# A change to a kernel

A Trainium2 kernel in raw Bass. Each change is traced through the code before it is run; then its result is given, and at the end why.

## The inputs

From the reference program:

~~~python
D_MODEL = 1024
BATCH = 1
SEQ = 128
DEPTH = 4
DEC_BATCH = 1
DEC_SEQ = 256
PAST_LEN = 128
GRID_W = 64
N_MIXERS = 3
N_GMLP_LAYERS = (DEPTH + 2) // 3
N_SSD_LAYERS = (DEPTH + 1) // 3
N_HGRN_LAYERS = DEPTH // 3
ALPHA = (2.0 * DEPTH) ** 0.25
BETA = (8.0 * DEPTH) ** -0.25
LN_EPS = 1e-5
GMLP_CHUNK = 128
GMLP_WIDTH = 2 * D_MODEL
GMLP_GROUPS = 8
GMLP_GROUP_DIM = GMLP_WIDTH // GMLP_GROUPS
SSD_INNER = 2 * D_MODEL
SSD_HEADDIM = 64
SSD_HEADS = SSD_INNER // SSD_HEADDIM
SSD_GROUPS = 4
SSD_STATE = 128
SSD_CONV = 3
SSD_CHUNK = 128
SSD_CONV_DIM = SSD_INNER + 2 * SSD_GROUPS * SSD_STATE
SSD_IN_DIM = SSD_INNER + SSD_CONV_DIM + 2 * SSD_HEADS
HGRN_HEADS = 8
HGRN_KDIM = 128
HGRN_VDIM = D_MODEL // HGRN_HEADS
HGRN_KW = HGRN_HEADS * HGRN_KDIM
HGRN_VW = HGRN_HEADS * HGRN_VDIM
HGRN_CHUNK = 64
HGRN_IN_DIM = 3 * HGRN_KW + 2 * HGRN_VW
N_EXPERTS = 16
N_EXPERT_GROUPS = 4
EXPERTS_PER_GROUP = N_EXPERTS // N_EXPERT_GROUPS
TOP_K = 2
D_EXPERT = 256
~~~

The reference program's inputs, by name, type and shape:

~~~text
x_prompt: float32 [1, 128, 1024]
x_sample: float32 [1, 256, 1024]
state_ssd: float32 [1, 1, 2, 32, 64, 128]
state_hgrn: float32 [1, 1, 2, 8, 128, 128]
c: float32 [1, 1024]
c_ctx: float32 [1024]
w_mod: float32 [4, 1024, 6144]
b_mod: float32 [4, 6144]
ln_g: float32 [4, 2, 1024]
ln_b: float32 [4, 2, 1024]
gmlp_w_in: float32 [2, 1024, 4096]
gmlp_ln_g: float32 [2, 2048]
gmlp_ln_b: float32 [2, 2048]
gmlp_w_s: float32 [2, 8, 128, 128]
gmlp_b_s: float32 [2, 8, 128]
gmlp_w_out: float32 [2, 2048, 1024]
ssd_w_in: float32 [1, 1024, 5184]
ssd_conv_w: float32 [1, 3, 3072]
ssd_conv_b: float32 [1, 3072]
ssd_dt_bias: float32 [1, 2, 32]
ssd_a_log: float32 [1, 2, 32]
ssd_d_skip: float32 [1, 32]
ssd_norm_g: float32 [1, 2048]
ssd_w_out: float32 [1, 2048, 1024]
hgrn_w_in: float32 [1, 1024, 5120]
hgrn_lb_logits: float32 [4, 2, 1024]
hgrn_norm_g: float32 [1, 128]
hgrn_w_out: float32 [1, 1024, 1024]
moe_w_router: float32 [1024, 16]
moe_b_router: float32 [16]
moe_w_gu: float32 [4, 16, 1024, 512]
moe_w_down: float32 [4, 16, 256, 1024]
~~~

## The kernel

This version passes the check below. Parts that the changes do not touch are left out, as marked.

~~~python
import math
from contextlib import ExitStack
import concourse.bass as bass
import numpy as np
from concourse import mybir
F32 = mybir.dt.float32
F32R = mybir.dt.float32r
U32 = mybir.dt.uint32
I32 = mybir.dt.int32
BF16 = mybir.dt.bfloat16
ALU = mybir.AluOpType
ACT = mybir.ActivationFunctionType
AX = mybir.AxisListType
P = 128
D = 1024
KD = D // P
# ... lines 17 to 23 left out
GW = 2 * D
# ... lines 25 to 32 left out
SUB = 1024
RAW = 4
RING = 8
SPL = 4
# ... lines 37 to 43 stand in the diff
COLS = [("bmod", DEPTH * 48), ("lng", DEPTH * 16), ("lnb", DEPTH * 16), ("glng", 32), ("glnb", 32),
        ("convw", 72), ("convb", 24), ("dskip", 16), ("sng", 16), ("lbl", 64), ("hng", 1), ("cond", 16),
        ("dtb", 64), ("alog", 64), ("brout", 16), ("gkey", NG), ("ekey", NE)]
COL, _at = {}, 0
# ... lines 48 to 51 left out
def moe_mods(l):
    n = MODC - 2 * MOD_GROUP
    return {j * STEPS // n: j for j in range(n)} if l + 1 < DEPTH else {}
def moe_order(l):
    mods, order = moe_mods(l), []
    for s in range(STEPS):
        order += [("A", s), ("B", s)] + ([("M", mods[s])] if s in mods else []) + ([("D", s - 1)] if s else [])
    return order + [("D", STEPS - 1)]
def stream_plan():
    places, rows, wide = {}, [], []
    def part(name, n, k=KD, w=False):
        for _ in range(n):
# ... lines 64 to 70 stand in the diff
        if kind == "gmlp":
            for c in range(8):
                part(("mod", 0), 0 if l else V_MODS[c], 0)
                part((l, "v"), 1)
            part((l, "u"), 8)
        elif kind == "ssd":
            part((l, "dt"), 1); part((l, "xs"), 12); part((l, "z"), 8)
        else:
            part((l, "q"), 4)
            for c in range(8):
                part(("mod", l), 1 if c < MOD_GROUP else 0, 0)
                part((l, "f"), 1)
            part((l, "i"), 4); part((l, "g"), 4)
            outs, k = 4, KD
        for c in range(outs):
            for owner, _ in out_mods(l, c, outs):
                part(("mod", owner), 1, 0)
            part((l, "out"), 1, k)
        for what, _ in moe_order(l):
            part(("mod", l + 1) if what == "M" else (l, what), 1, 0 if what == "M" else -1, True)
    return places, rows, ring_slots(wide)
def ring_slots(wide):
    slots, fills, before, held, count, narrow, i = [], [], [], {}, [0] * RING, 0, 0
# ... lines 94 to 106 left out
def out_mods(l, c, outs):
    todo = ([(l, MODC - MOD_GROUP + j) for j in range(MOD_GROUP)] if l % 3 < 2 else []) + \
           ([(l + 1, j) for j in range(MOD_GROUP)] if l + 1 < DEPTH else [])
# ... lines 110 to 117 left out
def trunk(nc, A, O):
    places, chunk_rows, (slot_of, fill_of, held_before) = stream_plan()
    NCHUNK = len(chunk_rows)
    NSUB = 2 * NCHUNK
    order_of = [s for s in range(NSUB) if chunk_rows[s // 2] > 0]
    nth = [0]
# ... lines 124 to 129 stand in the diff
    with ctx:
        def sem(name):
            return ctx.enter_context(nc.semaphore(name))
        place = [0]
        limit = 53200 * 4
# ... lines 135 to 144 left out
        ring = at("ring", [P, RING, 2 * SUB], F32, place[0])
# ... lines 146 to 155 left out
        ident = fixed("ident", [P, P])
# ... lines 157 to 159 left out
        cond = fixed("cond_s", [P, KD, 2])
# ... lines 161 to 163 left out
        def ar(name, shape, dt=F32, kb=0.0):
            return at(name, shape, dt, AR + int(kb * KB))
# ... lines 166 to 174 left out
        AR = place[0]
        sq = ar("ln_sq", [P, KD, T], F32, 0)
        h32 = ar("h32", [P, KD, T], F32, 12)
# ... lines 178 to 183 stand in the diff
        gws = ar("gws", [P, 8, P], F32, 72)
        gu = ar("gu", [P, 4, T], F32, 76)
        gat = ar("gat", [P, T], F32, 82)
# ... lines 187 to 194 left out
        thi = at("thi", [P, NT, D], F32R, hoff)
        tlo = at("tlo", [P, NT, D], F32R, hoff + 4 * KD * T)
        iota = ar("iota", [P, NW * P], F32, 36)
        ohi = ar("ohi", [P, NW, D], F32R, 0)
        olo = ar("olo", [P, NW, D], F32R, 24)
# ... lines 200 to 248 left out
        hv = ar("hv", [P, NT, D], F32, 60)
# ... lines 250 to 264 left out
        hon = ar("hon", [P, 2, T], F32, 80)
        hsq = ar("hsq", [P, 2, T], F32, 84)
        ps = ctx.enter_context(nc.psum_tensor("ps", [P, 8, 512], F32))
        def bank(b):
# ... lines 269 to 275 stand in the diff
            group_ready rank_done slot_ready spread_ready gid_ready cw_ready cws_done cws_ready dslot_ready srow_done srow_ready
            gather_done xg_ready moe_used sg_ready hid_ready hidt_done hidt_ready ohi_ready olo_ready back_ready moe_done
            dve_step act_step pool_step out_done ssd_in gstat_done gstd_done dt_act dt_vec acs_done
            stage_ready conv_ready xbc_ready xpose_done xpose_read cb_done cb_read s0_in
# ... lines 280 to 284 left out
        S = {n: sem(n) for n in names}
# ... lines 286 to 289 left out
        def _(sp):
            def load(c, src):
                p = held_before[c]
                if p is None:
                    if slot_of[c] >= RAW:
# ... lines 295 to 300 stand in the diff
                    sp.wait_ge(S["moe_used"], used[p])
                fill(c, src)
            def fill(c, src):
                dst = ring[:, slot_of[c], :].rearrange("p (k n) -> p k n", k=src.shape[1])
                sp.dma_start(dst, src).then_inc(raw_in[slot_of[c]], 16)
            def run(name, start, end, view, lo=0):
                for j in range(start, end):
                    load(places[name][j], view[lo + j])
            def load_mod(l, q):
                load(places["mod", l][q], mview[l][q // MOD_GROUP][q % MOD_GROUP])
            def run_out(l, view):
                outs = len(places[l, "out"])
                for c in range(outs):
                    for owner, q in out_mods(l, c, outs):
                        load_mod(owner, q)
                    load(places[l, "out"][c], view[c])
            v8 = lambda w: w.rearrange("(k p) (c n) -> c p k n", p=P, n=2 * P)
            v16 = lambda w: w.rearrange("(k p) (c n) -> c p k n", p=P, n=P)
# ... lines 319 to 325 stand in the diff
                    sp.dma_start(ident[:, :], A["masks"][:, 0:P]).then_inc(S["x_in"], 16)
                    sp.dma_start(le0[:, :], A["masks"][:, P:2 * P]).then_inc(S["const_in"], 16)
                    sp.dma_start(wrt[:, :, :], A["w_router"].rearrange("(k p) e -> p k e", p=P)).then_inc(S["router_in"], 16)
            for l in range(DEPTH):
                kind = ("gmlp", "ssd", "hgrn")[l % 3]
                if kind == "gmlp":
                    g = l // 3
                    win = v8(A["gmlp_w_in"][g])
                    if l:
                        for c in range(EARLY):
                            load(places[l, "v"][c], win[8 + c])
                        sp.wait_ge(S["hl_ready"], 8 * (l + 1))
                    sp.dma_start(gws[:, :, :], A["gmlp_ws"][g]).then_inc(S["gmlp_in"], 16)
                    sp.dma_start(gbs[:, :, :], A["gmlp_bs"][g:g + 1, :].partition_broadcast(P)).then_inc(S["gmlp_in"], 16)
                    for c in range(EARLY if l else 0, 8):
                        for j in range(0 if l else V_MODS[c]):
                            load_mod(0, START_MODS + sum(V_MODS[:c]) + j)
                        load(places[l, "v"][c], win[8 + c])
                    run((l, "u"), 0, 8, win)
                    run_out(l, v16(A["gmlp_w_out"][g]))
                elif kind == "ssd":
# ... lines 347 to 350 left out
                    sp.wait_ge(S["hl_ready"], 8 * (l + 1))
                    sp.dma_start(tri[:, :, :], A["masks"][:, P:3 * P]).then_inc(S["ssd_in"], 16)
                    sp.dma_start(lim[:, :, :], A["masks"][:, 3 * P:5 * P]).then_inc(S["ssd_in"], 16)
# ... lines 354 to 356 left out
                    for g in range(SG_):
                        if g:
                            sp.wait_ge(S["y_read"], 6 * g)
                        else:
                            sp.wait_ge(S["acs_done"], 2)
                        sp.dma_start(s0[:, :, :], A["s_ssd"][:, :, g * 512:(g + 1) * 512].rearrange("d n c -> n d c")).then_inc(S["s0_in"], 16)
# ... lines 363 to 365 left out
                else:
                    w = v8(A["hgrn_w_in"][0])
                    run((l, "q"), 0, EARLY, w)
                    sp.wait_ge(S["hl_ready"], 8 * (l + 1))
                    sp.dma_start(lvl[:, :, :], A["levels"]).then_inc(S["hgrn_in"], 16)
                    sp.dma_start(hs0[:, :, :, :], A["s_hgrn"]).then_inc(S["hgrn_in"], 16)
                    run((l, "q"), EARLY, 4, w)
                    for c in range(8):
                        if c < MOD_GROUP:
                            load_mod(l, MODC - MOD_GROUP + c)
                        load(places[l, "f"][c], w[4 + c])
# ... lines 377 to 382 left out
                for what, j in moe_order(l):
                    if what == "M":
                        load_mod(l + 1, MOD_GROUP + j)
                        continue
                    w, e = divmod(j, EG)
                    if w >= NG and not first:
                        sp.wait_ge(S["gid_ready"], l + 1)
                        for i in range(NW - NG):
                            first[NG + i] = sp.value_load(gidx[0:1, i:i + 1], min_val=0, max_val=NE - EG)
                    one = slice(w * EG + e, w * EG + e + 1) if w < NG else bass.ds(first[w] + e, 1)
                    load(places[l, what][j], dn[one][0] if what == "D" else gu_[one][0][int(what == "B")])
            sp.wait_ge(S["x_ready"], 8 * (2 * DEPTH + 1))
            sp.dma_start(O["y_t"], x[:, :, :]).then_inc(S["out_done"], 16)
            sp.wait_ge(S["out_done"], 16)
            sp.wait_ge(S["st_out"], 16 * 2 * SG_)
            for d in range(2):
                sp.wait_ge(hst_out[d], 16 * HH)
        def sb(name, j=0):
            part = places[name]
            return 2 * part[j // 2] + j % 2 if j < 2 * len(part) else 2 * part[-1] + 2 + j - 2 * len(part)
# ... lines 403 to 412 left out
        def act_ssd(act, l, feed):
            for j in range(24):
# ... lines 415 to 428 left out
                act.wait_ge(S["sub_done"], nth[s] + 1)
# ... lines 430 to 432 left out
                act.activation(stg[:, j % 2, LC + 3:T + 3], ps[:, j % 4, LC:T], ACT.Copy).then_inc(S["stage_ready"], 1)
# ... lines 434 to 439 left out
            for n in range(15):
# ... lines 441 to 443 left out
                act.activation(dst, ps[:, 4 + n % 4, :], ACT.Copy).then_inc(S["xpose_read"], 1)
            for g in range(SG_):
                act.wait_ge(S["cb_done"], g + 1)
                act.activation(cb[:, :, :].rearrange("p t n -> p (t n)"), bank(6 + g % 2), ACT.Copy).then_inc(S["cb_read"], 1)
                for d in range(2):
                    act.wait_ge(S["st_done"], 4 * g + d + 1)
                    act.activation(sce[0][:, d, :, :].rearrange("p a b -> p (a b)"), ps[:, 4 + d, :], ACT.Copy).then_inc(S["stout_read"], 1)
# ... lines 451 to 453 left out
                for u in range(6 * g, 6 * g + 6):
# ... lines 455 to 468 left out
                    if z_pair(u) is not None:
                        act.wait_ge(S["sub_done"], nth[sb((l, "z"), z_pair(u) + 1)] + 1)
                        act.activation(ps[:, 4:6, 0:T], ps[:, 4:6, 0:T], ACT.Silu).then_inc(S["z_act"], 2)
            for j in range(17):
                if j % 2 == 0 and j < 8:
                    feed(sb((l, "z"), SCAN_Z + j // 2) + 3)
                if j % 2 == 0 and 2 <= j < 10:
                    f = SCAN_Z + j // 2 - 1
                    act.wait_ge(S["sub_done"], nth[sb((l, "z"), f)] + 1)
# ... lines 478 to 480 left out
                if j:
# ... lines 482 to 486 left out
                    act.activation(syh[:, j - 1, :], sgy[:, (j - 1) % 2, :], ACT.Copy).then_inc(S["syh_ready"], 1)
# ... lines 488 to 509 left out
        def pe_ssd(pe, l, claim, release, full, by_token, out_tiles):
            s = sb((l, "dt"))
            pe.wait_ge(S["lo_ready"], nth[s] + 2)
# ... lines 513 to 522 left out
            ins.then_inc(S["sub_done"], 2)
            for j in range(24):
                s = sb((l, "xs"), j)
                pe.wait_ge(S["lo_ready"], nth[s] + 1)
# ... lines 527 to 564 left out
            for g in range(SG_):
# ... lines 566 to 582 left out
                for u in range(6 * g, 6 * g + 6):
# ... lines 584 to 601 left out
                    if z_of(u) is not None:
                        f = z_of(u)
                        s = sb((l, "z"), f)
                        pe.wait_ge(S["lo_ready"], nth[s] + 1)
# ... lines 606 to 614 left out
            for j in range(16):
                if j % 2 == 0 and j < 8:
                    f = SCAN_Z + j // 2
                    s = sb((l, "z"), f)
                    pe.wait_ge(S["lo_ready"], nth[s] + 1)
# ... lines 620 to 626 left out
        def dve_ssd(dve, l, link, start_residual, residual, out_chunk_mods, mod_take):
            w3 = lambda n: dtw[:, n, :].rearrange("p (t h) -> p t h", t=NT)
            dve.wait_ge(S["sub_done"], nth[sb((l, "dt"))] + 2)
# ... lines 630 to 739 left out
            for m in range(KD):
                out_chunk_mods(l, m, 1)
                dve.wait_ge(S["sub_done"], nth[sb((l, "out"), 2 * m + 1)] + 1)
# ... lines 743 to 746 left out
        def act_hgrn(act, l, feed):
# ... lines 748 to 750 left out
            for j in range(8):
                s = sb((l, "q"), j)
                feed(s + 3)
                act.wait_ge(S["sub_done"], nth[s] + 1)
                act.activation(hq[:, j, :], bank(j % 4), ACT.Copy).then_inc(S["q_evac"], 1)
            for j in range(16):
                s = sb((l, "f"), j)
                feed(s + 3)
                act.wait_ge(S["sub_done"], nth[s] + 1)
                act.activation(hk[:, j // 8, j % 8, :], bank(j % 4), ACT.Sigmoid).then_inc(S["f_act"], 1)
            for c in range(4):
                s = sb((l, "i"), 2 * c)
                feed(s + 3)
                act.wait_ge(S["sub_done"], nth[s] + 2)
# ... lines 765 to 771 left out
            for h in range(HH):
# ... lines 773 to 780 left out
                if h:
                    act.wait_ge(S["o_done"], h)
                    act.activation(hq[:, h - 1, :], bank(2 + (h - 1) % 2), ACT.Copy).then_inc(S["o_read"], 1)
# ... lines 784 to 790 left out
                for j in range(2):
# ... lines 792 to 794 left out
                    act.activation(hsto[j][:, :], ps[:, 6 + j, 0:P], ACT.Copy).then_inc(S["stout_read"], 1)
                    act.wait_ge(S["stout_read"], 2 * SG_ + 2 * h + j + 1)
                    act.dma_start(O["n_hgrn"][:, j, h, :], hsto[j][:, :]).then_inc(hst_out[j], 16)
                for j in range(LEVELS):
                    n = LEVELS * h + j
                    act.wait_ge(S["u_sub"], n + 1)
                    act.wait_ge(S["w_sub"], n + 1)
                    act.activation(uw_at(h, j + 1)[:, :, :], uw_at(h, j + 1)[:, :, :], ACT.Exp).then_inc(S["u_exp"], 1)
            act.wait_ge(S["o_done"], HH)
            act.activation(hq[:, HH - 1, :], bank(2 + (HH - 1) % 2), ACT.Copy).then_inc(S["o_read"], 1)
# ... lines 805 to 821 left out
            for j in range(9):
                if j < 8:
                    s = sb((l, "g"), j)
                    feed(s + 3)
                    act.wait_ge(S["sub_done"], nth[s] + 1)
# ... lines 827 to 829 left out
                if j:
                    act.wait_ge(S["hon_ready"], j)
                    act.activation(hoh[:, j - 1, :], hon[:, (j - 1) % 2, :], ACT.Copy).then_inc(S["hoh_ready"], 1)
# ... lines 833 to 845 left out
        def pool_hgrn(pool, l, feed):
# ... lines 847 to 852 left out
            for h in range(HH):
# ... lines 854 to 856 left out
                for j in range(LEVELS + 1):
                    if j < LEVELS:
# ... lines 859 to 863 left out
                        pool.tensor_tensor(W[:, :, 0, :], G[:, :, 0, :], rg, ALU.subtract).then_inc(S["w_sub"], 1)
                    if j:
                        pool.wait_ge(S["u_exp"], LEVELS * h + j)
                        W = uw_at(h, j)[:, 1, :]
                        pool.tensor_tensor(W, W, hq[:, h, :], ALU.mult).then_inc(S["wq_ready"], 1)
# ... lines 869 to 872 left out
        def pe_hgrn(pe, l, claim, release, full, by_token, out_tiles, mod_sum):
            for part, n, name in (("q", 8, "q_evac"), ("f", 16, "f_act")):
                for j in range(n):
                    s = sb((l, part), j)
                    pe.wait_ge(S["lo_ready"], nth[s] + 1)
# ... lines 878 to 881 left out
            for c in range(4):
                s = sb((l, "i"), 2 * c)
                pe.wait_ge(S["lo_ready"], nth[s] + 2)
# ... lines 885 to 892 left out
            pe.wait_ge(S["mod_read"], 6 * l + 6)
            pe.wait_ge(S["hgrn_in"], 32)
            for h in range(HH):
# ... lines 896 to 904 left out
                for j in range(4):
# ... lines 906 to 909 left out
                    pe.transpose(ps[:, 4 + n % 2, 0:P], hkh[:, n % 2, :], ident[:, :]).then_inc(S["khT_done"], 1)
# ... lines 911 to 913 left out
                for j in range(LEVELS + 1):
                    n = (LEVELS + 1) * h + j
                    pe.wait_ge(S["uw_ready"], n + 1)
                    if j:
                        pe.wait_ge(S["wq_ready"], LEVELS * h + j)
# ... lines 919 to 940 left out
            def g_tile(j):
                s = sb((l, "g"), j)
                pe.wait_ge(S["lo_ready"], nth[s] + 1)
# ... lines 944 to 957 left out
        def dve_hgrn(dve, l, link, start_residual, residual, out_chunk_mods, mod_take, mod_chunk):
# ... lines 959 to 1062 left out
            for m in range(KD):
                out_chunk_mods(l, m, 2)
                dve.wait_ge(S["sub_done"], nth[sb((l, "out"), m)] + 1)
# ... lines 1066 to 1068 left out
        def split_waits(eng, n):
            c = order_of[n] // 2
            chunk_in(eng, c)
            if n >= SPL:
                eng.wait_ge(S["sub_done"], n - SPL + 1)
            for l in range(DEPTH - 1):
                if n == nth[end_of_experts(l)]:
                    eng.wait_ge(S["moe_used"], used[places[l, "D"][-1]])
                    eng.wait_ge(S["mac_step"], 4 * (mod_at.index(places["mod", l + 1][MODC - MOD_GROUP - 1]) + 1))
        def chunk_in(eng, c):
            eng.wait_ge(raw_in[slot_of[c]], 16 * fill_of[c])
# ... lines 1080 to 1093 left out
        def _(act):
            chain = Chain(act, S["act_step"])
            fed = [0]
            def high(n):
                s0 = order_of[n]
                split_waits(act, n)
                act.activation(split_sub(whi, s0), raw_sub(s0), ACT.Copy).then_inc(S["hi_ready"], 1)
            def feed(upto):
                first = min(upto - SPL + 1, NSUB)
                while fed[0] <= min(nth[first] + SPL - 1, nth[NSUB] - 1) and order_of[fed[0]] // 2 < first // 2 + RAW:
                    high(fed[0])
                    fed[0] += 1
            def layer_norm(q, last=False):
# ... lines 1107 to 1112 left out
                for k in range(KD):
# ... lines 1114 to 1116 left out
                    if w and not last:
                        act.wait_ge(S["h32_ready"], 8 * (q + 1) + k + 1)
                        act.activation(hh[:, k, :], h32[:, k, :], ACT.Copy).then_inc(S["hh_ready"], 1)
            def gmlp(l):
                u = l // 3
                for c in range(8):
                    s = sb((l, "v"), 2 * c)
                    feed(s + 3)
                    act.wait_ge(S["sub_done"], nth[s] + 2)
# ... lines 1126 to 1131 left out
                def product_high(j):
                    act.wait_ge(S["s32_ready"], 16 * u + j + 1)
                    act.activation(gsh[:, j, :], gs32[:, j % 2, :], ACT.Copy).then_inc(S["sh_ready"], 1)
                for j in range(16):
                    s = sb((l, "u"), j)
                    feed(s + 3)
                    act.wait_ge(S["sub_done"], nth[s] + 1)
# ... lines 1139 to 1148 left out
            def experts(l):
                n0 = STEPS * l
                def tokens_high(i):
                    act.wait_ge(S["tok_done"], 6 * l + i + 1)
                    act.activation(thi[:, i % NT, (i // NT) * 512:(i // NT) * 512 + 512], ps[:, i % 4, :], ACT.Copy).then_inc(S["thi_ready"], 1)
                def hidden_over(s):
                    act.wait_ge(S["hidt_done"], n0 + s + 1)
                    if s >= 2:
                        act.wait_ge(S["moe_used"], used[places[l, "D"][s - 2]])
                    act.activation(hidt[:, s % 2, :, :].rearrange("p a n -> p (a n)"), ps[:, 2, (s % 2) * DE:(s % 2 + 1) * DE],
                                   ACT.Copy).then_inc(S["hidt_ready"], 1)
                def window_high(w):
                    act.wait_ge(S["moe_used"], used[places[l, "D"][EG * w + EG - 1]])
                    for h in range(2):
                        act.activation(ohi[:, w, 512 * h:512 * h + 512], ps[:, OUT_BANKS[w % 2][h], :], ACT.Copy).then_inc(S["ohi_ready"], 1)
# ... lines 1164 to 1169 left out
                for k in range(KD):
                    act.wait_ge(S["gather_done"], 16 * l + 2 * k + 1)
                    act.activation(xg[:, 0:NG, k, :], ps[:, 2 * (k % 2), :].rearrange("p (w n) -> p w n", n=P), ACT.Copy).then_inc(S["xg_ready"], 1)
                    act.wait_ge(S["gather_done"], 16 * l + 2 * k + 2)
                    act.activation(xg[:, NG:NW, k, :], ps[:, 2 * (k % 2) + 1, 0:(NW - NG) * P].rearrange("p (w n) -> p w n", n=P),
                                   ACT.Copy).then_inc(S["xg_ready"], 1)
                for s in range(STEPS):
                    if s:
                        hidden_over(s - 1)
                    act.wait_ge(S["moe_used"], used[places[l, "B"][s]])
                    if s >= 2:
                        act.wait_ge(S["hid_ready"], n0 + s - 1)
                    act.activation(sg[:, s % 2, :], ps[:, s % 2, 0:DE], ACT.Silu).then_inc(S["sg_ready"], 1)
                    if s and s % EG == 0:
                        window_high(s // EG - 1)
                hidden_over(STEPS - 1)
# ... lines 1186 to 1191 stand in the diff
            feed(sb((0, "v")) + 3)
            for l in range(DEPTH):
                if l % 3 == 0:
                    gmlp(l)
                elif l % 3 == 1:
# ... lines 1197 to 1205 left out
        def _(pool):
            chain = Chain(pool, S["pool_step"])
            fed = [0]
            def low(n):
                s0 = order_of[n]
                pool.wait_ge(S["hi_ready"], n + 1)
                pool.tensor_tensor(split_sub(wlo, s0), raw_sub(s0), split_sub(whi, s0).bitcast(F32),
                                   ALU.subtract).then_inc(S["lo_ready"], 1)
            def feed(upto):
                first = min(upto - SPL + 1, NSUB)
                while fed[0] <= min(nth[first] + SPL - 1, nth[NSUB] - 1) and order_of[fed[0]] // 2 < first // 2 + RAW:
                    low(fed[0])
                    fed[0] += 1
# ... lines 1219 to 1230 left out
            def experts(l):
                pool.wait_ge(S["sub_done"], nth[2 * places[l, "out"][-1] + 2])
# ... lines 1233 to 1235 left out
            pool.memset(mean_d[:, :], 1.0 / D)
            pool.memset(ones_b[:, :], 1.0)
            pool.iota(gbase[:, :], [[P, NG]], base=0, channel_multiplier=0, allow_small_or_imprecise_dtypes=True)
# ... lines 1239 to 1244 stand in the diff
            pool.wait_ge(S["const_in"], 16)
            pool.tensor_tensor(below[:, :], le0[:, :], ident[:, :], ALU.subtract).then_inc(S["below_set"], 1)
            for l in range(DEPTH):
                if l % 3 == 0:
                    gmlp(l)
                elif l % 3 == 1:
# ... lines 1251 to 1259 left out
        def _(pe):
            release = {}
            def claim(b, name, value):
                if b in release:
                    pe.wait_ge(*release[b])
                release[b] = (S[name], value)
# ... lines 1266 to 1269 left out
            def full(s0, out, rhi, rlo, k0=0, first=True, last=True, arrives=None):
                for k in range(KD):
                    w = slice(k * P, (k + 1) * P)
# ... lines 1273 to 1276 left out
                ins.then_inc(S["sub_done"], 1)
            def by_token(s0, outs, arrives=None):
                pair = lambda w, k: w[:, nth[s0] % SPL:nth[s0] % SPL + 2, k * P:(k + 1) * P]
                outs = [o.rearrange("p (a n) -> p a n", a=2) for o in outs]
                for k in range(KD):
                    if arrives is not None:
                        pe.wait_ge(S["hl_ready"], 8 * arrives + k + 1)
                    for t in range(NT):
                        tk = slice(t * P, (t + 1) * P)
                        pe.matmul(outs[t], hh[:, k, tk], pair(whi, k), start=(k == 0), stop=False)
                        pe.matmul(outs[t], hl[:, k, tk], pair(whi, k), start=False, stop=False)
# ... lines 1288 to 1299 stand in the diff
                if k == 0:
                    claim(6, "diff_ready", 4 * q + 4)
                ins = pe.matmul(bank(6), mean_d[:, :], y[:, k, :], start=(k == 0), stop=(k == KD - 1))
                if k == KD - 1:
                    ins.then_inc(S["mean_done"], 1)
            def variance(q):
                claim(5, "std_ready", q + 1)
# ... lines 1307 to 1310 left out
            def out_tiles(l, rhi, rlo, halves, ready, count):
                q = 2 * l
                for m in range(KD):
                    claim(m % 4, "y_ready", 8 * q + m + 1)
                    for h in range(halves):
                        s = sb((l, "out"), halves * m + h)
                        pe.wait_ge(S["lo_ready"], nth[s] + 1)
                        full(s, bank(m % 4), rhi, rlo, 8 * h, h == 0, h == halves - 1, None if m else (ready, count + 8 * h))
                    for group in sums_after(l, m):
                        mod_sum(group)
# ... lines 1321 to 1323 left out
            def gmlp(l):
                u = l // 3
                for c in range(8):
                    s = sb((l, "v"), 2 * c)
                    pe.wait_ge(S["lo_ready"], nth[s] + 2)
# ... lines 1329 to 1336 stand in the diff
                    for t in range(NT):
                        ins = pe.matmul(ps[:, 4 + j % 2, t * P:(t + 1) * P], gv[:, t, j * P:(j + 1) * P], gws[:, j // 2, :],
                                        start=True, stop=True)
                    ins.then_inc(S["mix_done"], 1)
                for j in range(16):
                    s = sb((l, "u"), j)
                    pe.wait_ge(S["lo_ready"], nth[s] + 1)
                    claim(j % 4, "u_evac", 16 * u + j + 1)
                    full(s, bank(j % 4), hh, hl)
                    if j == 0:
                        pe.wait_ge(S["gmlp_in"], 32 * (u + 1))
                        for h in range(2):
                            claim(6 + h, "rows_read", 2 * u + h + 1)
                            if h:
                                pe.wait_ge(S["mod_read"], 6 * l + 5)
# ... lines 1352 to 1360 left out
            def experts(l):
                n0, q, mods = STEPS * l, 2 * l + 1, moe_mods(l)
                for t in range(NT):
                    claim(4 + t, "route_ready", l + 1)
                def to_tokens(half):
                    for t in range(NT):
                        i = NT * half + t
                        claim(i % 4, "tlo_ready", 2 * NT * l + i + 1)
                        for k in range(4):
                            ins = pe.transpose(ps[:, i % 4, k * P:(k + 1) * P], h32[:, 4 * half + k, toks(t)], ident[:, :])
# ... lines 1371 to 1384 left out
                claim(4, "slot_ready", l + 1)
# ... lines 1386 to 1393 left out
                for k in range(KD):
                    for part, (a, b) in enumerate(((0, NG * P), (NG * P, NW * P))):
                        at_bank = 2 * (k % 2) + part
                        claim(at_bank, "xg_ready", 16 * l + 2 * k + part + 1)
# ... lines 1398 to 1403 left out
                claim(5, "cws_ready", l + 1)
# ... lines 1405 to 1410 left out
                claim(6, "srow_ready", l + 1)
                pe.matmul(bank(6), ones[:, :], dslot[:, :, :].rearrange("p t n -> p (t n)"), start=True, stop=True).then_inc(S["srow_done"], 1)
                def whole(what, s, k):
                    c = places[l, what][s]
                    return ring[:, slot_of[c], :].rearrange("p (k n) -> p k n", k=k)
                def hidden_over(s):
                    pe.wait_ge(S["hid_ready"], n0 + s + 1)
                    if s == 0:
                        claim(2, "hidt_ready", n0 + STEPS)
                    elif s >= 2:
                        pe.wait_ge(S["hidt_ready"], n0 + s - 1)
                    for i in range(2):
                        ins = pe.transpose(ps[:, 2, (s % 2) * DE + i * P:(s % 2) * DE + (i + 1) * P], hid[:, s % 2, i * P:(i + 1) * P], ident[:, :])
                    ins.then_inc(S["hidt_done"], 1)
                def gate_up(s):
                    w, e = divmod(s, EG)
                    claim(s % 2, "hid_ready", n0 + s + 1)
                    for k in range(KD):
                        what = "AB"[k // 4]
                        if k % 4 == 0:
                            chunk_in(pe, places[l, what][s])
# ... lines 1432 to 1436 left out
                def down(s):
                    w, e = divmod(s, EG)
                    chunk_in(pe, places[l, "D"][s])
                    pe.wait_ge(S["hidt_ready"], n0 + s + 1)
                    if e == 0:
                        for h in range(2):
                            claim(OUT_BANKS[w % 2][h], "olo_ready", 2 * (NW * l + w) + h + 1)
                    for k in range(2):
                        for h in range(2):
                            ins = pe.matmul(ps[:, OUT_BANKS[w % 2][h], :], hidt[:, s % 2, k, :], whole("D", s, 2)[:, k, 512 * h:512 * h + 512],
# ... lines 1447 to 1450 left out
                for s in range(STEPS):
                    gate_up(s)
                    if s:
                        down(s - 1)
                        if s - 1 in mods and mods[s - 1] % MOD_GROUP == MOD_GROUP - 1:
                            mod_sum(6 * (l + 1) + 1 + mods[s - 1] // MOD_GROUP)
# ... lines 1457 to 1459 left out
                for m in range(KD):
                    claim(m % 3, "y_ready", 8 * q + m + 1)
# ... lines 1462 to 1465 left out
                        ins = pe.matmul(bank(m % 3), olo[:, w, m * P:(m + 1) * P], back[:, w, :], start=False, stop=(w == NW - 1))
                    ins.then_inc(S["moe_done"], 1)
                    if m:
# ... lines 1469 to 1476 stand in the diff
                elif l % 3 == 1:
                    pe_ssd(pe, l, claim, release, full, by_token, out_tiles)
                else:
                    pe_hgrn(pe, l, claim, release, full, by_token, out_tiles, mod_sum)
                variance(2 * l)
                experts(l)
                variance(2 * l + 1)
        @block.vector
        def _(dve):
# ... lines 1486 to 1492 stand in the diff
                    dve.wait_ge(S["cond_ready"], 1)
                elif q == 0:
                    dve.wait_ge(S["mod_summed"], m // MOD_GROUP)
                for k in range(2):
                    for v in range(2):
                        by = cond[:, 2 * q + k, v:v + 1]
# ... lines 1499 to 1505 stand in the diff
            def mod_take(group):
                l, g = divmod(group, 6)
                dve.wait_ge(S["mod_summed"], group + 1)
                dve.tensor_tensor(mods[:, l % 2, 8 * g:8 * g + 8, :], ps[:, 7, 0:16].rearrange("p (j c) -> p j c", c=2),
                                  c_("bmod", 48 * l + 8 * g, 8).unsqueeze(2).to_broadcast([P, 8, 2]), ALU.add).then_inc(S["mod_read"], 1)
# ... lines 1511 to 1514 left out
            def prepare_scale(l, which):
                par, sc, sh = (l % 2, 32, 24) if which == 0 else ((l + 1) % 2, 8, 0)
                dve.wait_ge(S["mod_read"], 6 * l + 5 + (6 if which else 0))
# ... lines 1518 to 1543 left out
            def start_residual(q):
                dve.wait_ge(S["x_ready"], 8 * (q + 1))
                dve.wait_ge(S["mod_read"], 6 * (q // 2) + 5)
# ... lines 1547 to 1552 left out
            def gmlp(l):
                u = l // 3
                if l == 0:
                    for m in range(START_MODS, START_MODS + sum(V_MODS)):
                        mod_chunk(m)
                        if m % MOD_GROUP == MOD_GROUP - 1:
                            mod_take(m // MOD_GROUP)
# ... lines 1560 to 1592 left out
                for m in range(KD):
                    out_chunk_mods(l, m, 1)
                    dve.wait_ge(S["sub_done"], nth[sb((l, "out"), 2 * m + 1)] + 1)
# ... lines 1596 to 1663 left out
            def tokens_low(l, i):
                dve.wait_ge(S["thi_ready"], 2 * NT * l + i + 1)
                a = slice((i // NT) * 512, (i // NT) * 512 + 512)
                dve.tensor_tensor(tlo[:, i % NT, a], ps[:, i % 4, :], thi[:, i % NT, a].bitcast(F32), ALU.subtract).then_inc(S["tlo_ready"], 1)
            def experts(l):
                n0, mods = STEPS * l, moe_mods(l)
                last_of = lambda s: s in mods and mods[s] % MOD_GROUP == MOD_GROUP - 1
# ... lines 1671 to 1684 left out
                for s in range(STEPS):
# ... lines 1686 to 1693 left out
                    if last_of(s - 2):
                        mod_take(6 * (l + 1) + 1 + mods[s - 2] // MOD_GROUP)
                    if s in mods:
                        mod_chunk(MODC * (l + 1) + MOD_GROUP + mods[s])
                    if 3 * EG + 2 <= s < 3 * EG + 2 + NW:
                        i = s - 3 * EG - 2
                        if i == 0:
                            dve.wait_ge(S["srow_ready"], l + 1)
                            dve.wait_ge(S["moe_used"], used[places[l, "B"][3 * EG - 1]])
                        dve.tensor_scalar(back[:, i, :], srow[:, :], pcol[:, i:i + 1], None, ALU.is_equal).then_inc(S["back_ready"], 1)
                for s in range(STEPS, STEPS + 2):
                    if last_of(s - 2):
                        mod_take(6 * (l + 1) + 1 + mods[s - 2] // MOD_GROUP)
                window_low(NW - 1)
                dve.wait_ge(S["moe_used"], used[places[l, "D"][STEPS - 1]])
                start_residual(2 * l + 1)
# ... lines 1710 to 1722 stand in the diff
            for k in range(KD):
                modulate(x, k)
            for l in range(DEPTH):
                if l % 3 == 0:
                    gmlp(l)
                elif l % 3 == 1:
                    dve_ssd(dve, l, link, start_residual, residual, out_chunk_mods, mod_take)
                else:
                    dve_hgrn(dve, l, link, start_residual, residual, out_chunk_mods, mod_take, mod_chunk)
# ... lines 1732 to 1743 left out
        same = (i[:, None] // (2 * h)) == (i[None, :] // (2 * h))
# ... lines 1745 to 1747 left out
def positions():
    grid_w, quarter = 64, D // 4
# ... lines 1750 to 1753 left out
    ar, ac = r[:, None] * freq[None, :], col[:, None] * freq[None, :]
    pos = np.concatenate([np.sin(ar), np.cos(ar), np.sin(ac), np.cos(ac)], -1).astype(np.float32)
    return np.ascontiguousarray(pos.T.reshape(KD, P, LS).transpose(1, 0, 2))
def kernel(**inputs):
# ... lines 1758 to 1760 left out
    tiles = lambda a: a.reshape(-1, P).T
# ... lines 1762 to 1764 left out
    cond = np.stack([f["c_ctx"].reshape(KD, P), f["c"].reshape(KD, P)], 1)
    columns = [tiles(f["b_mod"]), tiles(f["ln_g"]), tiles(f["ln_b"]), tiles(f["gmlp_ln_g"]), tiles(f["gmlp_ln_b"]),
               tiles(f["ssd_conv_w"]), tiles(f["ssd_conv_b"]), tiles(np.repeat(f["ssd_d_skip"], SP_, 1)),
               tiles(f["ssd_norm_g"]), tiles(f["hgrn_lb_logits"]), tiles(f["hgrn_norm_g"]), tiles(cond),
# ... lines 1769 to 1796 left out
~~~

## The check

Each version is built for the chip and then run in the instruction-level simulator with its race detector on. The run must end, and the outputs must be finite and agree with the reference within bounds. A version can fail by a data race, a semaphore race, a deadlock, NaN or inf, wrong values, a read of memory that it has not written, or a refusal by the build. The simulator fills memory that was never written with NaN and refuses most reads of bytes that still belong to an earlier tile.

## Change 1, to the kernel above

~~~diff
--- before.py
+++ after.py
@@ -37,7 +37,8 @@
 MODC = 6 * D // 256
 MOD_GROUP = MODC // 6
 START_MODS = 2 * MOD_GROUP
-V_MODS = (2,) * 6 + (0,) * 2
+V_MODS = (0,) + (2,) * 6 + (0,)
+PE_GROUPS = (1,)
 EARLY = 3
 NW = 6
 STEPS = NW * EG
@@ -64,7 +65,10 @@
             places.setdefault(name, []).append(len(rows))
             rows.append(k)
             wide.append(w)
-    part(("mod", 0), START_MODS, 0)
+    for _ in range(MOD_GROUP):
+        part(("mod", 0), 1, 0)
+        part("mod by PE", 1, -2)
+    places["mod", 0] += places["mod by PE"]
     for l in range(DEPTH):
         kind = ("gmlp", "ssd", "hgrn")[l % 3]
         outs, k = 8, 16
@@ -124,6 +128,8 @@
     for s in range(NSUB):
         nth.append(nth[-1] + (chunk_rows[s // 2] > 0))
     mod_at = [c for c in range(NCHUNK) if chunk_rows[c] == 0]
+    pe_mod_at = [c for c in range(NCHUNK) if chunk_rows[c] == -2]
+    group_of_mac = lambda group: group - sum(1 for g in PE_GROUPS if g < group)
     whole_at = [c for c in range(NCHUNK) if chunk_rows[c] < 0]
     used = {c: n + 1 for n, c in enumerate(whole_at)}
     ctx = ExitStack()
@@ -178,6 +184,7 @@
         std = ar("ln_std", [P, T], F32, 84)
         rstd = ar("ln_rstd", [P, T], F32, 86)
         macc = ar("macc", [P, 2, D], F32, 76)
+        mrow = ar("mrow", [P, 512], F32, 84)
         gv = ar("gv", [P, NT, GW], F32, 0)
         gsh = ar("gsh", [P, 16, T], F32R, 24)
         gsl = ar("gsl", [P, 16, T], F32R, 48)
@@ -269,7 +276,7 @@
             return ps[:, b, 0:T]
         raw_in = [sem(f"raw_in{i}") for i in range(RING)]
         hst_out = [sem(f"hst_out{d}") for d in range(2)]
-        names = """cols_in x_in consts_set hi_ready lo_ready sub_done w_sub wq_ready mac_step mod_summed mod_read cond_ready
+        names = """cols_in x_in consts_set hi_ready lo_ready sub_done w_sub wq_ready mac_step pe_mod_used mod_row mod_summed mod_read cond_ready
             h32_ready hh_ready hl_ready y_ready mean_done diff_ready sq_ready var_done std_ready norm_ready x_ready
             v_evac v_norm u_evac rows_done rows_read mix_done a_ready s32_ready sh_ready sl_ready gmlp_in
             router_in router_done route_ready const_in below_set iota_ready tok_done thi_ready tlo_ready
@@ -295,6 +302,8 @@
                         sp.wait_ge(S["sub_done"], nth[2 * c])
                 elif chunk_rows[p] > 0:
                     sp.wait_ge(S["sub_done"], nth[2 * p] + 2)
+                elif chunk_rows[p] == -2:
+                    sp.wait_ge(S["pe_mod_used"], pe_mod_at.index(p) + 1)
                 elif chunk_rows[p] == 0:
                     sp.wait_ge(S["mac_step"], 4 * (mod_at.index(p) + 1))
                 else:
@@ -319,7 +328,7 @@
             sp.dma_start(cols[:, :], A["cols"]).then_inc(S["cols_in"], 16)
             mview = [A["w_mod"][l].rearrange("(q k p) (g n) -> g q p k n", p=P, k=2, n=D) for l in range(DEPTH)]
             for j in range(START_MODS):
-                load_mod(0, j)
+                load_mod(0, j // 2 + MOD_GROUP * (j % 2))
                 if j == 3:
                     sp.dma_start(x[:, :, :], A["x_t"]).then_inc(S["x_in"], 16)
                     sp.dma_start(h32[:, :, 0:LS], A["pos_t"]).then_inc(S["x_in"], 16)
@@ -1186,6 +1195,11 @@
                 window_high(NW - 1)
             act.wait_ge(S["cols_in"], 16)
             act.activation(cond[:, :, :].rearrange("p k c -> p (k c)"), c_("cond", 0, 16), ACT.Silu).then_inc(S["cond_ready"], 1)
+            act.wait_ge(S["pe_mod_used"], MOD_GROUP)
+            for h in range(2):
+                ins = act.activation(mrow[32 * h:32 * h + 2, :], ps[32 * h:32 * h + 2, 6, :], ACT.Copy)
+            ins.then_inc(S["mod_row"], 1)
+            feed(sb((0, "v")) + 1)
             for k in range(KD):
                 act.wait_ge(S["h32_ready"], k + 1)
                 act.activation(hh[:, k, :], h32[:, k, :], ACT.Copy).then_inc(S["hh_ready"], 1)
@@ -1239,6 +1253,7 @@
             pool.iota(gover[:, :], [[-P, NG]], base=(NG - 1) * P, channel_multiplier=0, allow_small_or_imprecise_dtypes=True)
             pool.iota(pcol[:, :], [[P, NW]], base=0, channel_multiplier=1, allow_small_or_imprecise_dtypes=True)
             pool.memset(eps[:, :], EPS).then_inc(S["consts_set"], 1)
+            feed(sb((0, "v")) + 1)
             hidden_low(0)
             feed(sb((0, "v")) + 3)
             pool.wait_ge(S["x_in"], 48)
@@ -1288,12 +1303,29 @@
                         ins = pe.matmul(outs[t], hh[:, k, tk], pair(wlo, k), start=False, stop=(k == KD - 1))
                 ins.then_inc(S["sub_done"], 2)
             def mod_sum(group):
-                pe.wait_ge(S["mac_step"], 16 * (group + 1))
+                pe.wait_ge(S["mac_step"], 16 * (group_of_mac(group) + 1))
                 claim(7, "mod_read", group + 1)
                 for j in range(KD):
                     for v in range(2):
                         ins = pe.matmul(ps[:, 7, 2 * j + v:2 * j + v + 1], macc[:, v, j * P:(j + 1) * P], ones[:, 0:1],
                                         start=True, stop=True)
+                ins.then_inc(S["mod_summed"], 1)
+            def mod_product(l, q, b):
+                c = places["mod", l][q]
+                chunk_in(pe, c)
+                w = ring[:, slot_of[c], :].rearrange("p (k n) -> p k n", k=2)
+                for k in range(2):
+                    at_k = 2 * (q % MOD_GROUP) + k
+                    for h in range(2):
+                        ins = pe.matmul(ps[32 * h:32 * h + 2, b, :], cond[:, at_k, :], w[:, k, 512 * h:512 * h + 512],
+                                        start=(at_k == 0), stop=(at_k == KD - 1))
+                ins.then_inc(S["pe_mod_used"], 1)
+            def mod_turn(group):
+                pe.wait_ge(S["mod_row"], PE_GROUPS.index(group) + 1)
+                claim(7, "mod_read", group + 1)
+                for j in range(KD):
+                    r = slice(32 * (j // 4), 32 * (j // 4) + 2)
+                    ins = pe.transpose(ps[:, 7, 2 * j:2 * j + 2], mrow[r, (j % 4) * P:(j % 4 + 1) * P], ident[r, r])
                 ins.then_inc(S["mod_summed"], 1)
             def mean_step(q, k):
                 pe.wait_ge(S["y_ready"], 8 * q + k + 1)
@@ -1329,8 +1361,8 @@
                     for t in range(NT):
                         claim(3 * (c % 2) + t, "v_evac", 8 * u + c + 1)
                     by_token(s, [ps[:, 3 * (c % 2) + t, 0:256] for t in range(NT)], None if c else l)
-                    if l == 0 and c in (1, 3, 5):
-                        mod_sum(2 + c // 2)
+                    if l == 0 and c in (2, 4, 6):
+                        mod_sum(1 + c // 2)
                 def mix(j):
                     pe.wait_ge(S["v_norm"], 3 * u + 3)
                     claim(4 + j % 2, "a_ready", 16 * u + j + 1)
@@ -1469,8 +1501,13 @@
                         mean_step(q, m - 1)
                 mean_step(q, KD - 1)
             pe.wait_ge(S["consts_set"], 1)
+            pe.wait_ge(S["cond_ready"], 1)
+            claim(6, "mod_row", 1)
+            for j in range(MOD_GROUP):
+                mod_product(0, MOD_GROUP + j, 6)
+            pe.wait_ge(S["x_in"], 48)
+            mod_turn(1)
             mod_sum(0)
-            mod_sum(1)
             for l in range(DEPTH):
                 if l % 3 == 0:
                     gmlp(l)
@@ -1486,7 +1523,8 @@
             chain = Chain(dve, S["dve_step"])
             link = chain.link
             def mod_chunk(m):
-                c, q = mod_at[m], m % MOD_GROUP
+                q, steps = m % MOD_GROUP, 4 * (MOD_GROUP * group_of_mac(m // MOD_GROUP) + m % MOD_GROUP)
+                c = mod_at[steps // 4]
                 chunk_in(dve, c)
                 w = ring[:, slot_of[c], :].rearrange("p (k n) -> p k n", k=2)
                 if m == 0:
@@ -1499,7 +1537,7 @@
                         if q == 0 and k == 0:
                             ins = dve.tensor_scalar(macc[:, v, :], w[:, k, :], by, None, ALU.mult)
                         else:
-                            dve.wait_ge(S["mac_step"], 4 * m + 2 * k + v - 1)
+                            dve.wait_ge(S["mac_step"], steps + 2 * k + v - 1)
                             ins = dve.scalar_tensor_tensor(out=macc[:, v, :], in0=w[:, k, :], scalar=by, in1=macc[:, v, :],
                                                            op0=ALU.mult, op1=ALU.add)
                         ins.then_inc(S["mac_step"], 1)
@@ -1710,13 +1748,13 @@
                 for m in range(KD):
                     dve.wait_ge(S["moe_done"], 8 * l + m + 1)
                     residual(l, m, bank(m % 3), 40)
-            for m in range(START_MODS):
+            for m in range(MOD_GROUP):
                 mod_chunk(m)
-                if m % MOD_GROUP == MOD_GROUP - 1:
-                    mod_take(m // MOD_GROUP)
-            dve.wait_ge(S["mod_read"], 2)
             dve.wait_ge(S["x_in"], 48)
             dve.tensor_tensor(x[:, :, LC:T], x[:, :, LC:T], h32[:, :, 0:LS], ALU.add).then_inc(S["x_ready"], 8)
+            mod_take(1)
+            mod_take(0)
+            dve.wait_ge(S["mod_read"], 2)
             dve.wait_ge(S["x_ready"], 8)
             link(dve.tensor_scalar(cmod[:, 0, :, :], mods[:, 0, 8:16, :], 1.0, None, ALU.add))
             link(dve.tensor_copy(cmod[:, 1, :, :], mods[:, 0, 0:8, :]))
~~~

### Trace

1. Hunks in order.
- Constants: `V_MODS = (0,) + (2,) * 6 + (0,)`, `PE_GROUPS = (1,)`.
- Plan: four mod chunks of kind 0 interleaved with four of kind -2, then joined to `places["mod", 0]`.
- Tables: `pe_mod_at`, `group_of_mac`.
- `mrow`, [P, 512] F32 at arena 84 KB.
- Semaphores `pe_mod_used`, `mod_row`.
- SP: a ring release branch for kind -2, and a new load order.
- ACT: bank 6 to `mrow`, and an earlier `feed`. Pool: an earlier `feed`.
- PE: `mod_sum` threshold, `mod_product` (bank 6), `mod_turn` (bank 7), `mod_sum` moved to c in (2, 4, 6), new prologue.
- DVE: `mod_chunk` indexing, and a prologue with `mod_take(1)` before `mod_take(0)`.

2. Plan. MODC = 24, MOD_GROUP = 4, START_MODS = 8. The loop gives kind 0 to chunks 0, 2, 4, 6 and kind -2 to 1, 3, 5, 7, so `places["mod", 0]` starts [0, 2, 4, 6, 1, 3, 5, 7]. SP loads `j // 2 + MOD_GROUP * (j % 2)`: q = 0, 4, 1, 5, 2, 6, 3, 7, that is chunks 0 to 7 in rising order. The DMA order matches the plan. `V_MODS` still sums to 12, so 8 + 12 = 20 are loaded as before.

3. `mod_chunk` indexing. For m = 0..3, group 0: `group_of_mac(0)` = 0, steps 0, 4, 8, 12, and `mod_at[0..3]` = chunks 0, 2, 4, 6. For m = 8, group 2: `group_of_mac` = 1, steps = 16, `mod_at[4]` is the first chunk of group 2. `mod_sum(2)` then needs `16 * 2` = 32 steps, and groups 0 and 2 supply 32. In v, group 2's four chunks sit at c = 1 and 2, and its sum follows c = 2. These counts agree.

4. Operands of `mod_product`. `cond[:, at_k, :]` is [P, 2] and the moving part is [P, 512] F32, so each output fills one bank row at partitions 0:2 or 32:34. `at_k` runs 0..7. Do the two `start` flags clear each other in bank 6? The Trainium skill's PSUM page gives the zero region as bank by written 32-partition quadrant, and the two halves are in different quadrants. The accumulation groups stay separate.

5. `mrow`. ACT waits for `pe_mod_used` >= 4, which the last of four products supplies, then copies ps[0:2, 6] and ps[32:34, 6]. It writes partitions 0:2 and 32:34; `mod_turn` reads exactly those after `mod_row` >= 1. The bytes span 84 to 86 KB, beside `rstd` at 86 and over `std`, which the first layer norm uses later. All bytes read have a writer. `ident` is guarded by `x_in` >= 48 before `mod_turn`.

6. `mod_turn` writes bank 7 with j = 0..3 from rows 0:2 and j = 4..7 from rows 32:34. Is that two row tiles into one bank? The PSUM page says different row tiles must not write one bank at the same time, and no wait stands between j = 3 and j = 4. This is a possible bank conflict on hardware. It rests on overlap of two matmuls in one in-order queue; whether the simulator's detector reports it is not settled by the printed lines.

7. Bank 7 handshake in the new prologue. PE runs `mod_turn(1)` and then `mod_sum(0)`. In `mod_turn(1)`, `claim(7, "mod_read", group + 1)` is the first claim on bank 7: `if b in release` is false, nothing is waited for, and `release[7]` becomes (`mod_read`, 2). The last transpose raises `mod_summed` from 0 to 1.

8. `mod_sum(0)` first waits for `mac_step` >= 16 * (0 + 1) = 16. DVE's four `mod_chunk` calls give 4 * 4 = 16, so that passes. Next comes `claim(7, "mod_read", 1)`. Bank 7 is now in `release`, so PE executes `pe.wait_ge(mod_read, 2)`. `mod_read` is 0 at this time.

9. Who raises `mod_read`? Only `mod_take` does in the printed code. DVE, after the four chunks and the position add, runs `mod_take(1)`: `dve.wait_ge(S["mod_summed"], group + 1)` is a wait for 2. `mod_summed` stands at 1. Its second increment would be the last matmul of `mod_sum(0)`, which lies behind PE's wait for `mod_read` >= 2.

10. Could another engine break this? `mod_summed` is raised by `mod_sum` and `mod_turn` alone, both on PE, and PE's next instructions stand behind the blocked wait. `mod_take(0)`, which needs only `mod_summed` >= 1, comes after `mod_take(1)` in DVE's own program order, so it cannot run. Even if it did, `mod_read` would be 1, short of 2. The two queues hold each other: PE at `mod_read` 2, DVE at `mod_summed` 2. No schedule changes this, since both orders are program orders of a single queue.

11. `whole_at`, unchanged: `[c for c in range(NCHUNK) if chunk_rows[c] < 0]`. Kind -2 also satisfies `< 0`, so chunks 1, 3, 5, 7 take the counts 1..4 in `used`. The first expert chunk then has `used` = 5 rather than 1. The new products raise `pe_mod_used`, not `moe_used`. The increments of `moe_used` stand in lines left out, but numbering `n + 1` over expert chunks matches one increment per chunk. ACT's wait `used[places[0, "B"][0]]` would be 6 when two chunks are done, and `down(0)` depends on that ACT result. That is a second hang, later than the first.

12. SP. The new branch waits on `pe_mod_used` up to `pe_mod_at.index(p) + 1`, at most 4, and the products reach 4. ACT's `feed` and Pool's earlier `feed` do not release bank 7 or raise either blocked semaphore.

13. Weighing. Step 10's cycle is certain on every schedule and is met in the prologue, before layer 0 computes. Step 11 is another hang behind it. Step 6's row-tile overlap comes slightly earlier but is only possible, and both writes are from one in-order TensorE queue. Operands, spaces and written bytes closed. The forecast is a deadlock between PE and DVE over bank 7.

Verdict before the run: it deadlocks (chance of passing: 3 in 100).

### Result

The version failed with a data race.

~~~text
PsumBankConflict: PSUM bank conflict (core 0): PE WRITE(ps) and the earlier PE WRITE(ps) both use PSUM bank 7, partitions 0-31, and nothing orders them: the earlier instruction is PE instruction #20 and engine PE is only synchronized with PE instructions through #16. PSUM collision: two Tensor Engine matmuls from different row tiles (stationary operands at SBUF partitions 0 and 32, tiling mode 32x128) write the same PSUM bank quadrant (partitions 0-127 and 0-127) without ordering. The PE array runs different row tiles of one tiling mode concurrently; on trn2 this is NRT error 1004 (PSUM_COLLISION) at 4 or more fp32 columns per matmul and silently wrong sums at 1-2 columns.
Prior Instruction I-5640 :  PE Matmult out=[dt.float32@ps_set+3590:[[4096, 128], [1, 2]]] in=[dt.float32@ident_58_set:[[128, 2], [1, 2]], dt.float32@mrow_76_set+384:[[512, 2], [1, 128]]] start_tensor_calc=True stop_tensor_calc=True is_transpose=True tile_size=(32, 128) tile_position=(0, 0) 
Current Instruction I-5641 :  PE Matmult out=[dt.float32@ps_set+3592:[[4096, 128], [1, 2]]] in=[dt.float32@ident_58_set+4128:[[128, 2], [1, 2]], dt.float32@mrow_76_set+16384:[[512, 2], [1, 128]]] start_tensor_calc=True stop_tensor_calc=True is_transpose=True tile_size=(32, 128) tile_position=(32, 0) 
~~~

## Trying a fix

Step 6 found it: PE instruction #20 is `mod_turn`'s j = 3, row tile (0, 0), and j = 4 at (32, 0) writes bank 7 unordered. A completion wait must separate them. Steps 7 to 11 name two later hangs, cured by group order and kind -1 in `whole_at`.

~~~diff
--- before.py
+++ after.py
@@ -131,5 +131,5 @@
     pe_mod_at = [c for c in range(NCHUNK) if chunk_rows[c] == -2]
     group_of_mac = lambda group: group - sum(1 for g in PE_GROUPS if g < group)
-    whole_at = [c for c in range(NCHUNK) if chunk_rows[c] < 0]
+    whole_at = [c for c in range(NCHUNK) if chunk_rows[c] == -1]
     used = {c: n + 1 for n, c in enumerate(whole_at)}
     ctx = ExitStack()
@@ -277,5 +277,5 @@
         raw_in = [sem(f"raw_in{i}") for i in range(RING)]
         hst_out = [sem(f"hst_out{d}") for d in range(2)]
-        names = """cols_in x_in consts_set hi_ready lo_ready sub_done w_sub wq_ready mac_step pe_mod_used mod_row mod_summed mod_read cond_ready
+        names = """cols_in x_in consts_set hi_ready lo_ready sub_done w_sub wq_ready mac_step pe_mod_used mod_row mod_half mod_summed mod_read cond_ready
             h32_ready hh_ready hl_ready y_ready mean_done diff_ready sq_ready var_done std_ready norm_ready x_ready
             v_evac v_norm u_evac rows_done rows_read mix_done a_ready s32_ready sh_ready sl_ready gmlp_in
@@ -1327,4 +1327,7 @@
                     r = slice(32 * (j // 4), 32 * (j // 4) + 2)
                     ins = pe.transpose(ps[:, 7, 2 * j:2 * j + 2], mrow[r, (j % 4) * P:(j % 4 + 1) * P], ident[r, r])
+                    if j == 3:
+                        ins.then_inc(S["mod_half"], 1)
+                        pe.wait_ge(S["mod_half"], PE_GROUPS.index(group) + 1)
                 ins.then_inc(S["mod_summed"], 1)
             def mean_step(q, k):
@@ -1507,6 +1510,6 @@
                 mod_product(0, MOD_GROUP + j, 6)
             pe.wait_ge(S["x_in"], 48)
+            mod_sum(0)
             mod_turn(1)
-            mod_sum(0)
             for l in range(DEPTH):
                 if l % 3 == 0:
@@ -1753,6 +1756,6 @@
             dve.wait_ge(S["x_in"], 48)
             dve.tensor_tensor(x[:, :, LC:T], x[:, :, LC:T], h32[:, :, 0:LS], ALU.add).then_inc(S["x_ready"], 8)
+            mod_take(0)
             mod_take(1)
-            mod_take(0)
             dve.wait_ge(S["mod_read"], 2)
             dve.wait_ge(S["x_ready"], 8)
~~~

The wait on `mod_half` completes j = 0 to 3 before row tile 32 starts. With group 0 first on both engines, `mod_summed` 1 and 2 and `mod_read` 1 and 2 rise in claim order. The first expert chunk again has `used` = 1. The remaining risk is an unseen overlap of `mrow` at 84 KB, such as `gbs`, whose address is left out, or an unseen count. One more semaphore is a small risk. Chance of passing: 77 in 100.

The patched version passed the check.

The run confirms that the patched version passes as a whole; it was not run on a chip. No run tested the group order or the `whole_at` hunk alone. The `mod_half` wait cures the fault. It gives up any overlap of the transposes of j = 3 and j = 4, and `mod_turn(1)` now stands behind `mod_sum(0)`. A second bank for j = 4 to 7 would also separate them, but `mod_take` reads bank 7 alone.

## Why change 1 failed

The deciding rule is in the message, and the Trainium skill's PSUM page agrees: different row tiles may not write one bank quadrant at the same time, and software must order them. Disjoint columns do not help. Before the change bank 7 was written by `mod_sum`, whose operands span all partitions.

A chip would be harmed too: at two fp32 columns per matmul, message and page both give silently wrong sums (this kernel not run on a chip).

The trace in hindsight. Step 6 reached the exact pair but left it as only possible, and step 13 ranked it below the deadlock because "both writes are from one in-order TensorE queue". The Trainium skill's TensorE page shows matmuls of different row tiles running concurrently, about 4 ns apart; in-order start and completion does not separate them. The slice `r` and the absent wait were printed, and `mod_turn(1)` precedes `mod_sum(0)` in the failing version, so this pair is met before the wait that step 8 found.

The cycle of steps 7 to 10 stands by the printed code (not run): PE waits for `mod_read` 2, DVE for `mod_summed` 2. The patched version lacks it, with `mod_sum(0)` and `mod_take(0)` first.

Step 11's `whole_at` fault also stands as likely (not run), since the increments of `moe_used` are left out, and is removed by `== -1`.

To carry over. When a change adds small matmuls or transposes whose operands start at different 32-partition rows, check that no two of them from different row tiles of one tiling mode write one PSUM bank quadrant without a wait or an explicit drain; TensorE queue order and disjoint columns do not suffice.
